# Attention output computed channel-major, with the softmax denominator broadcast through a diagonal matmul

A Trainium2 kernel in raw Bass, reviewed for correctness before it was run.

## The reference

~~~python
import jax, jax.numpy as jnp
from jax import lax
import numpy as np
D_MODEL = 1024
BATCH = 1
SEQ = 1024
DEPTH = 2
N_META = 16
CONV_CH = 512
CONV_K = 31
ATT_HEADS = 8
HEAD_DIM = 64
ATT_WIDTH = ATT_HEADS * HEAD_DIM
IDX_HEADS = 8
IDX_DIM = 64
TOPK_MAX = 256
Q_BLOCK = 128
ROPE_THETA = 10000.0
AB_SPLIT_WIDTHS = (CONV_CH, CONV_CH, ATT_WIDTH, ATT_WIDTH, ATT_WIDTH, IDX_HEADS * IDX_DIM, IDX_DIM, IDX_HEADS)
RNN_WIDTH = 1280
RNN_BLOCKS = 10
RNN_BLOCK_W = RNN_WIDTH // RNN_BLOCKS
RNN_CONV_K = 4
RG_C = 8.0
N_GROUPS = 4
EXPERTS_PER_GROUP = 8
N_EXPERTS = N_GROUPS * EXPERTS_PER_GROUP
TOP_K_INNER = 2
D_EXPERT = 512
EXPERT_BLOCK = 128
LN_EPS = 1e-5
DN_ALPHA = (2 * DEPTH) ** 0.25
DN_BETA = (8 * DEPTH) ** -0.25
N_EVEN = (DEPTH + 1) // 2
N_ODD = DEPTH // 2
kernel_name = 'hybrid_conv_dsa_rglru_hmoe'
def layer_norm(x, g, b):
    xf = x.astype(jnp.float32)
    mu = jnp.mean(xf, axis=-1, keepdims=True)
    var = jnp.mean(jnp.square(xf - mu), axis=-1, keepdims=True)
    y = (xf - mu) * lax.rsqrt(var + LN_EPS) * g.astype(jnp.float32) + b.astype(jnp.float32)
    return y.astype(x.dtype)
def causal_depthwise_conv(x, w, b):
    width, ch = w.shape
    y = lax.conv_general_dilated(x, w[:, None, :].astype(x.dtype), window_strides=(1,),
                                 padding=[(width - 1, 0)], dimension_numbers=('NWC', 'WIO', 'NWC'),
                                 feature_group_count=ch)
    return y + b.astype(x.dtype)
def rope(t, pos):
    d = t.shape[-1]
    half = d // 2
    inv_freq = ROPE_THETA ** (-2.0 * jnp.arange(half, dtype=jnp.float32) / d)
    ang = pos.astype(jnp.float32)[:, None] * inv_freq[None, :]
    cos = jnp.cos(ang)[None, :, None, :]
    sin = jnp.sin(ang)[None, :, None, :]
    t1 = t[..., :half].astype(jnp.float32)
    t2 = t[..., half:].astype(jnp.float32)
    return jnp.concatenate([t1 * cos - t2 * sin, t1 * sin + t2 * cos], axis=-1).astype(t.dtype)
def sparse_index_attention(q, k, v, qi, ki, wi, topk):
    bsz, length = q.shape[:2]
    n_blocks = -(-length // Q_BLOCK)
    padded = n_blocks * Q_BLOCK
    def pad(t):
        return jnp.pad(t, [(0, 0), (0, padded - length)] + [(0, 0)] * (t.ndim - 2))
    q, k, v, qi, ki, wi = (pad(t) for t in (q, k, v, qi, ki, wi))
    key_pos = jnp.arange(padded)
    ki32 = ki.astype(jnp.float32)
    take = jax.vmap(lambda t, i: t[i])
    def to_blocks(t):
        return jnp.moveaxis(t.reshape((bsz, n_blocks, Q_BLOCK) + t.shape[2:]), 1, 0)
    def block(args):
        qb, qib, wib, qpos = args
        logits = jnp.einsum('bqhd,bsd->bqhs', qib.astype(jnp.float32), ki32) * (IDX_DIM ** -0.5)
        score = jnp.einsum('bqhs,bqh->bqs', jax.nn.relu(logits), wib.astype(jnp.float32))
        score = jnp.where((key_pos[None, :] <= qpos[:, None])[None], score, -jnp.inf)
        _, idx = lax.top_k(score, topk)
        valid = idx <= qpos[None, :, None]
        k_sel = take(k, idx)
        v_sel = take(v, idx)
        s = jnp.einsum('bqhd,bqkhd->bqhk', qb.astype(jnp.float32), k_sel.astype(jnp.float32)) * (HEAD_DIM ** -0.5)
        p = jax.nn.softmax(jnp.where(valid[:, :, None, :], s, -jnp.inf), axis=-1)
        return jnp.einsum('bqhk,bqkhd->bqhd', p, v_sel.astype(jnp.float32)).astype(qb.dtype)
    out = lax.map(block, (to_blocks(q), to_blocks(qi), to_blocks(wi), key_pos.reshape(n_blocks, Q_BLOCK)))
    return jnp.moveaxis(out, 0, 1).reshape(bsz, padded, ATT_HEADS, HEAD_DIM)[:, :length]
def conv_sparse_attn_mixer(h, pos, n_keys, w_in, conv_w, conv_b, ln_g, ln_b, w_out):
    bsz, length, _ = h.shape
    offsets = np.cumsum(AB_SPLIT_WIDTHS)[:-1].tolist()
    a_val, a_gate, q, k, v, qi, ki, wi = jnp.split(h @ w_in, offsets, axis=-1)
    a = a_val * jax.nn.sigmoid(a_gate)
    a = jax.nn.silu(layer_norm(causal_depthwise_conv(a, conv_w, conv_b), ln_g, ln_b))
    q = rope(q.reshape(bsz, length, ATT_HEADS, HEAD_DIM), pos)
    k = rope(k.reshape(bsz, length, ATT_HEADS, HEAD_DIM), pos)
    v = v.reshape(bsz, length, ATT_HEADS, HEAD_DIM)
    qi = rope(qi.reshape(bsz, length, IDX_HEADS, IDX_DIM), pos)
    ki = rope(ki[:, :, None, :], pos)[:, :, 0]
    wi = wi * (IDX_HEADS ** -0.5)
    topk = min(TOPK_MAX, n_keys // 4)
    o = sparse_index_attention(q, k, v, qi, ki, wi, topk).reshape(bsz, length, ATT_WIDTH)
    return jnp.concatenate([a, o], axis=-1) @ w_out
def rg_lru(xr, w_a, b_a, w_x, b_x, lam):
    bsz, length, width = xr.shape
    xb = xr.reshape(bsz, length, RNN_BLOCKS, RNN_BLOCK_W)
    r = jax.nn.sigmoid(jnp.einsum('blnc,ncd->blnd', xb, w_a).reshape(bsz, length, width) + b_a).astype(jnp.float32)
    i = jax.nn.sigmoid(jnp.einsum('blnc,ncd->blnd', xb, w_x).reshape(bsz, length, width) + b_x).astype(jnp.float32)
    log_a = -RG_C * r * jax.nn.softplus(-lam.astype(jnp.float32))
    a = jnp.exp(log_a)
    u = jnp.sqrt(-jnp.expm1(2.0 * log_a)) * (i * xr.astype(jnp.float32))
    def combine(left, right):
        a1, b1 = left
        a2, b2 = right
        return a1 * a2, a2 * b1 + b2
    _, hs = lax.associative_scan(combine, (a, u), axis=1)
    return hs.astype(xr.dtype)
def rglru_mixer(h, w_in, conv_w, conv_b, w_a, b_a, w_x, b_x, lam, w_out):
    gate, xr = jnp.split(h @ w_in, 2, axis=-1)
    xr = causal_depthwise_conv(xr, conv_w, conv_b)
    y = rg_lru(xr, w_a, b_a, w_x, b_x, lam)
    return (jax.nn.gelu(gate) * y) @ w_out
def grouped_expert_ffn(xf, eid, w_gate, w_up, w_down):
    n_tok, d = xf.shape
    n_pairs = eid.shape[0]
    n_exp = w_gate.shape[0]
    order = jnp.argsort(eid)
    e_sorted = eid[order]
    counts = jnp.bincount(eid, length=n_exp)
    padded = (counts + EXPERT_BLOCK - 1) // EXPERT_BLOCK * EXPERT_BLOCK
    start = jnp.cumsum(counts) - counts
    pend = jnp.cumsum(padded)
    pstart = pend - padded
    dest = (pstart[e_sorted] + jnp.arange(n_pairs) - start[e_sorted]).astype(jnp.int32)
    n_blocks = -(-(n_pairs + n_exp * (EXPERT_BLOCK - 1)) // EXPERT_BLOCK)
    cap = n_blocks * EXPERT_BLOCK
    tok = jnp.full((cap,), n_tok, jnp.int32).at[dest].set((order // TOP_K_INNER).astype(jnp.int32))
    block_expert = jnp.minimum(jnp.searchsorted(pend, jnp.arange(n_blocks) * EXPERT_BLOCK, side='right'), n_exp - 1)
    x_pad = jnp.concatenate([xf, jnp.zeros((1, d), xf.dtype)], axis=0)
    xb = x_pad[tok].reshape(n_blocks, EXPERT_BLOCK, d)
    def run(args):
        xblk, e = args
        return (jax.nn.silu(xblk @ w_gate[e]) * (xblk @ w_up[e])) @ w_down[e]
    yb = lax.map(run, (xb, block_expert)).reshape(cap, d)
    slot_of_pair = jnp.zeros((n_pairs,), jnp.int32).at[order].set(dest)
    return yb[slot_of_pair]
def hierarchical_moe(h, wg, bg, we, be, w_gate, w_up, w_down):
    bsz, length, d = h.shape
    n_tok = bsz * length
    xf = h.reshape(n_tok, d)
    g_prob = jax.nn.softmax((xf @ wg + bg).astype(jnp.float32), axis=-1)
    g_p, g_idx = lax.top_k(g_prob, 1)
    e_logits = (xf @ we + be).astype(jnp.float32).reshape(n_tok, N_GROUPS, EXPERTS_PER_GROUP)
    e_logits = jnp.take_along_axis(e_logits, g_idx[:, :, None], axis=1)[:, 0]
    e_top, e_idx = lax.top_k(e_logits, TOP_K_INNER)
    gate = g_p * jax.nn.softmax(e_top, axis=-1)
    expert = (g_idx * EXPERTS_PER_GROUP + e_idx).reshape(-1)
    y_pairs = grouped_expert_ffn(xf, expert, w_gate, w_up, w_down).reshape(n_tok, TOP_K_INNER, d)
    y = jnp.einsum('nkd,nk->nd', y_pairs, gate.astype(y_pairs.dtype))
    return y.reshape(bsz, length, d)
def setup_inputs(seed: int = 0) -> dict:
    key = jax.random.key(seed)
    it = iter(jax.random.split(key, 32))
    def nrm(shape, scale):
        return jax.random.normal(next(it), shape, jnp.float32) * scale
    in_ab = int(sum(AB_SPLIT_WIDTHS))
    a0 = jax.random.uniform(next(it), (N_ODD, RNN_WIDTH), jnp.float32, minval=0.9, maxval=0.999)
    s = a0 ** (1.0 / RG_C)
    lam = jnp.log(s) - jnp.log1p(-s)
    return {
        'x': nrm((BATCH, SEQ, D_MODEL), 1.0),
        'meta_tokens': nrm((N_META, D_MODEL), 1.0),
        'ab_w_in': nrm((N_EVEN, D_MODEL, in_ab), D_MODEL ** -0.5),
        'ab_conv_w': nrm((N_EVEN, CONV_K, CONV_CH), CONV_K ** -0.5),
        'ab_conv_b': nrm((N_EVEN, CONV_CH), 0.02),
        'ab_ln_g': 1.0 + nrm((N_EVEN, CONV_CH), 0.02),
        'ab_ln_b': nrm((N_EVEN, CONV_CH), 0.02),
        'ab_w_out': nrm((N_EVEN, CONV_CH + ATT_WIDTH, D_MODEL), (CONV_CH + ATT_WIDTH) ** -0.5 * DN_BETA),
        'c_w_in': nrm((N_ODD, D_MODEL, 2 * RNN_WIDTH), D_MODEL ** -0.5),
        'c_conv_w': nrm((N_ODD, RNN_CONV_K, RNN_WIDTH), RNN_CONV_K ** -0.5),
        'c_conv_b': nrm((N_ODD, RNN_WIDTH), 0.02),
        'c_gate_a_w': nrm((N_ODD, RNN_BLOCKS, RNN_BLOCK_W, RNN_BLOCK_W), RNN_BLOCK_W ** -0.5),
        'c_gate_a_b': nrm((N_ODD, RNN_WIDTH), 0.02),
        'c_gate_x_w': nrm((N_ODD, RNN_BLOCKS, RNN_BLOCK_W, RNN_BLOCK_W), RNN_BLOCK_W ** -0.5),
        'c_gate_x_b': nrm((N_ODD, RNN_WIDTH), 0.02),
        'c_lambda': lam,
        'c_w_out': nrm((N_ODD, RNN_WIDTH, D_MODEL), RNN_WIDTH ** -0.5 * DN_BETA),
        'moe_router_group_w': nrm((DEPTH, D_MODEL, N_GROUPS), D_MODEL ** -0.5),
        'moe_router_group_b': nrm((DEPTH, N_GROUPS), 0.01),
        'moe_router_expert_w': nrm((DEPTH, D_MODEL, N_EXPERTS), D_MODEL ** -0.5),
        'moe_router_expert_b': nrm((DEPTH, N_EXPERTS), 0.01),
        'moe_w_gate': nrm((DEPTH, N_EXPERTS, D_MODEL, D_EXPERT), D_MODEL ** -0.5),
        'moe_w_up': nrm((DEPTH, N_EXPERTS, D_MODEL, D_EXPERT), D_MODEL ** -0.5),
        'moe_w_down': nrm((DEPTH, N_EXPERTS, D_EXPERT, D_MODEL), D_EXPERT ** -0.5 * DN_BETA),
        'ln_mix_g': 1.0 + nrm((DEPTH, D_MODEL), 0.02),
        'ln_mix_b': nrm((DEPTH, D_MODEL), 0.02),
        'ln_ffn_g': 1.0 + nrm((DEPTH, D_MODEL), 0.02),
        'ln_ffn_b': nrm((DEPTH, D_MODEL), 0.02),
    }
def reference(x, meta_tokens, ab_w_in, ab_conv_w, ab_conv_b, ab_ln_g, ab_ln_b, ab_w_out,
              c_w_in, c_conv_w, c_conv_b, c_gate_a_w, c_gate_a_b, c_gate_x_w, c_gate_x_b, c_lambda, c_w_out,
              moe_router_group_w, moe_router_group_b, moe_router_expert_w, moe_router_expert_b,
              moe_w_gate, moe_w_up, moe_w_down, ln_mix_g, ln_mix_b, ln_ffn_g, ln_ffn_b):
    bsz, seq, d = x.shape
    meta = jnp.broadcast_to(meta_tokens[None].astype(x.dtype), (bsz, N_META, d))
    h = jnp.concatenate([meta, x], axis=1)
    pos = jnp.arange(N_META + seq)
    for layer in range(DEPTH):
        j = layer // 2
        if layer % 2 == 0:
            m = conv_sparse_attn_mixer(h, pos, seq, ab_w_in[j], ab_conv_w[j], ab_conv_b[j],
                                       ab_ln_g[j], ab_ln_b[j], ab_w_out[j])
        else:
            m = rglru_mixer(h, c_w_in[j], c_conv_w[j], c_conv_b[j], c_gate_a_w[j], c_gate_a_b[j],
                            c_gate_x_w[j], c_gate_x_b[j], c_lambda[j], c_w_out[j])
        h = layer_norm(DN_ALPHA * h + m, ln_mix_g[layer], ln_mix_b[layer])
        f = hierarchical_moe(h, moe_router_group_w[layer], moe_router_group_b[layer],
                             moe_router_expert_w[layer], moe_router_expert_b[layer],
                             moe_w_gate[layer], moe_w_up[layer], moe_w_down[layer])
        h = layer_norm(DN_ALPHA * h + f, ln_ffn_g[layer], ln_ffn_b[layer])
    return h[:, N_META:]
_drawn_inputs = setup_inputs
def setup_inputs(seed=0):
    import zlib
    import numpy as np
    out = dict(_drawn_inputs(seed))
    spreads = {}
    factors = {'ab_conv_b': 4.657,
     'ab_ln_g': 6.657,
     'ab_ln_b': 7.095,
     'c_gate_a_b': 33.95,
     'c_gate_x_b': 8.0,
     'moe_router_group_b': 6.628,
     'moe_router_expert_b': 7.085}
    for name, (base, spread) in spreads.items():
        noise = np.random.default_rng([zlib.crc32(name.encode()), seed]).standard_normal(out[name].shape)
        drawn = base * np.exp(spread * noise) if base else spread * noise
        out[name] = __import__('jax').numpy.asarray(drawn.astype(out[name].dtype))
    for name, factor in factors.items():
        out[name] = (out[name] * factor).astype(out[name].dtype)
    return out
~~~

## The kernel before

This version passed the check below.

Parts that the change does not touch are left out, as marked.

~~~python
from contextlib import ExitStack
import numpy as np
import concourse.bass as bass
from concourse import mybir
ALU = mybir.AluOpType
ACT = mybir.ActivationFunctionType
F32 = mybir.dt.float32
F32R = mybir.dt.float32r
I32 = mybir.dt.int32
U32 = mybir.dt.uint32
X = mybir.AxisListType.X
P = 128
D = 1024
KC = D // P
META = 16
SEQ = 1024
T = META + SEQ
TP = 1044
TC = TP // 3
NB = 1 + SEQ // P
CONV_CH, CONV_K = 512, 31
CT = CONV_CH // P
HEADS, HD = 8, 64
TOPK = 256
VW = HEADS * HD + HEADS
RNN = 1280
RT = RNN // P
RCONV = 4
NG, EPG, NE = 4, 8, 32
FE = 512
MAXB = -(-(2 * T + NE * (P - 1)) // P)
SLOTS = MAXB * P
ALPHA = float(4 ** 0.25)
EPS = 1e-5
NEG = -1.0e30
GLU_PAIRS = 4
INDEX_PAIRS = GLU_PAIRS + 3
PAIRS = INDEX_PAIRS + 4
ROT_PAIRS = PAIRS - GLU_PAIRS
ROT_QI, ROT_KI, ROT_Q, ROT_K = 0, 2, 3, 5
KEY_BITS = 32
EARLY_BITS = 13
C_ID, C_TRI, C_ONE, C_CAUSAL, C_I32, C_IB = 0, 128, 256, 384, 512, 544
C_ALL = C_IB + MAXB
def tok0(b):
    return 0 if b == 0 else META + P * (b - 1)
def toks(b):
# ... lines 48 to 61 left out
class Ctx:
# ... lines 63 to 73 left out
    def sb(self, name, shape, dtype=F32):
        return self.stack.enter_context(self.nc.sbuf_tensor(name, shape, dtype))
    def ps(self, name, shape):
        return self.stack.enter_context(self.nc.psum_tensor(name, shape, F32))
    def sem(self, name):
        self.sems.append(self.nc.alloc_semaphore(name))
# ... lines 80 to 120 left out
STORE_INC = 4 * 16
def project_pairs(nc, name, hT_hi, hT_lo, w_d, pair0, loops, act_step, step, steps, store=None, extra=None,
                  on_pool=False, beside=None):
    with Ctx(nc) as c:
# ... lines 125 to 166 left out
        def _(act):
            def split_hi(p, s):
                act.wait_ge(w_loaded[s], 16 * p + 16)
                if not (isinstance(p, int) and p == 0):
# ... lines 171 to 185 left out
            for s in range(2):
                take(len(loops) - 1, n_pairs - 1, s)
        def lows_and_steps(eng):
            def split_lo(p, s):
                eng.wait_ge(hi_done[s], p + 1)
                eng.tensor_tensor(w_lo[:, s, :], raw[:, s, :], w_hi[:, s, :].bitcast(F32), ALU.subtract
                                  ).then_inc(lo_done[s], 1)
            def work(kind, p, steps0):
                for s in range(2):
                    eng.wait_ge(taken[s], p + 2)
                if kind == len(loops) - 1 and store is not None:
                    eng.wait_ge(stored, (p - store0) * STORE_INC + STORE_INC)
                ch = Chain(eng, chain, steps0)
                step(eng, ch, kind, stage, tmp, p).then_inc(used, 1)
                assert ch.n == steps[kind]
            eng.sem_inc(used, 1)
            for s in range(2):
                split_lo(0, s)
            base = 0
            for kind, (a, b) in enumerate(loops):
                last = b == n_pairs
                with eng.Fori(a, b - last) as p:
                    for s in range(2):
                        split_lo(p + 1, s)
                    work(kind, p, (p - a) * steps[kind] + base)
                base += (b - last - a) * steps[kind]
            work(len(loops) - 1, n_pairs - 1, base)
        if on_pool:
            @block.gpsimd
# ... lines 215 to 224 left out
        def _(pe):
            with pe.Fori(0, n_pairs) as p:
                for s in range(2):
                    pe.wait_ge(lo_done[s], p + 1)
                    pe.wait_ge(taken[s], p + 1)
                    for j in range(3):
                        for k in range(KC):
                            a, m = slice(k * P, (k + 1) * P), slice(j * TC, (j + 1) * TC)
                            last = mm3(pe, ps[s][:, j, 0:TC], (w_hi[:, s, a], w_lo[:, s, a]),
                                       (hT_hi[:, k, m], hT_lo[:, k, m]), k == 0, k == KC - 1)
                    last.then_inc(mm_done[s], 1)
def rotary_pairs(nc, name, hT_hi, hT_lo, w_pairs_d, pair0, loops, cs, rot_d, rot0, glu=None, **kw):
    rot_kind = len(loops) - 1
    def extra(c):
        return {"u": c.sb(name + "_u", [P, 2, TP]), "ro": c.sb(name + "_ro", [P, 2, TP])}
# ... lines 240 to 243 left out
    def act_step(act, kind, stage, ps, s, p):
        fn = ACT.Sigmoid if kind != rot_kind and s == 0 else ACT.Copy
        return act.activation(stage[:, s, :].rearrange("p (j n) -> p j n", j=3), ps[:, :, 0:TC], fn)
    def step(eng, ch, kind, stage, t, p):
# ... lines 248 to 258 left out
def project_v(nc, hT_hi, hT_lo, wv_d, v):
    half = VW // 2
    with Ctx(nc) as c:
# ... lines 262 to 279 left out
        def _(pe):
            for b in range(NB):
                if b >= 2:
                    pe.wait_ge(taken, b - 1)
                m, n = slice(tok0(b), tok0(b) + toks(b)), toks(b)
                for k in range(KC):
                    if b == 0:
                        pe.wait_ge(lo_done, k + 1)
                    for j in range(2):
                        a = slice(j * half, (j + 1) * half)
                        last = mm3(pe, ps[b % 2][0:n, j, 0:half], (hT_hi[:, k, m], hT_lo[:, k, m]),
                                   (hi[:, k, a], lo[:, k, a]), k == 0, k == KC - 1)
# ... lines 292 to 303 left out
WIDTH = [tok0(b) + toks(b) for b in range(NB)]
AT = [sum(WIDTH[:b]) for b in range(NB + 1)]
PICKED = [b for b in range(NB) if WIDTH[b] > TOPK]
NPICK = len(PICKED)
# ... lines 308 to 311 left out
def index_scores(nc, const, rot_d, v, score):
    with Ctx(nc) as c:
        qi, ki_hi, ki_lo = c.sb("qi", [P, HEADS, TP], F32R), c.sb("ki_hi", [P, TP], F32R), c.sb("ki_lo", [P, TP], F32R)
        wi = c.sb("wi", [P, NB, HEADS])
        relu_out = c.sb("relu_out", [P, 2, TP])
        ps = [c.ps(f"ix_ps{s}", [P, 3 * 512]) for s in range(2)]
        k_loaded, hi_done, hi_copied, lo_done = (c.sem(n) for n in ("ki_loaded", "ix_hi", "ix_copied", "ix_lo"))
        q_loaded = [c.sem(f"qi_loaded{i}") for i in range(HEADS // 2)]
        mm_done, relu_done, add_done, chain = (c.sem(n) for n in ("ix_mm", "ix_relu", "ix_add", "ix_chain"))
        block = c.block()
        raw = ki_lo[:].bitcast(F32)
        @block.sync
        def _(sp):
            for p0 in (0, 64):
                sp.dma_start(raw[p0:p0 + 64, :], head_rows(rot_d, ROT_KI, (0, 1))[:, 0, :]).then_inc(k_loaded, 16)
            for h in range(0, HEADS, 2):
                for p0 in (0, 64):
                    sp.dma_start(qi[p0:p0 + 64, h:h + 2, :].bitcast(F32), head_rows(rot_d, ROT_QI, (h, 2))
                                 ).then_inc(q_loaded[h // 2], 16)
        @block.tensor
        def _(pe):
            pe.wait_ge(lo_done, HEADS + 1)
            pe.wait_ge(hi_copied, HEADS)
            for b in range(NB):
                for h in range(HEADS):
                    n = b * HEADS + h
                    if n >= 2:
                        pe.wait_ge(relu_done, n - 1)
                    for a, w in cut(WIDTH[b]):
                        o, q = ps[n % 2][0:toks(b), a:a + w], qi[:, h, tok0(b):tok0(b) + toks(b)]
                        pe.matmul(o, q, ki_hi[:, a:a + w], start=True, stop=False)
                        last = pe.matmul(o, q, ki_lo[:, a:a + w], start=False, stop=True)
                    last.then_inc(mm_done, 1)
        @block.scalar
        def _(act):
            act.wait_ge(k_loaded, 32)
            act.activation(ki_hi[:], raw[:], ACT.Copy).then_inc(hi_done, 1)
            for h in range(HEADS):
                act.wait_ge(q_loaded[h // 2], 32)
                if h >= 2:
# ... lines 352 to 354 left out
            for b in range(NB):
                for h in range(HEADS):
                    n = b * HEADS + h
                    act.wait_ge(mm_done, n + 1)
                    if n >= 2:
# ... lines 360 to 363 left out
        def _(dve):
            ch = Chain(dve, chain)
            dve.wait_ge(hi_done, 1)
            dve.tensor_tensor(ki_lo[:], raw[:], ki_hi[:].bitcast(F32), ALU.subtract).then_inc(lo_done, 1)
            for h in range(HEADS):
                dve.wait_ge(q_loaded[h // 2], 32)
                dve.tensor_copy(qi[0:64, h, :], qi[0:64, h, :].bitcast(F32)).then_inc(hi_copied, 1)
# ... lines 371 to 373 left out
            for b in range(NB):
                n = toks(b)
                ins = dve.tensor_scalar(wi[0:n, b, :], v[0:n, b, HEADS * HD:VW], float(np.float32(HEADS ** -0.5)),
                                        HD ** -0.5, ALU.mult, ALU.mult)
            ch.link(ins)
            for b in range(NB):
                q, s = toks(b), score[0:toks(b), AT[b]:AT[b] + WIDTH[b]]
                for h in range(HEADS):
                    n = b * HEADS + h
                    dve.wait_ge(relu_done, n + 1)
                    r, w = relu_out[0:q, n % 2, 0:WIDTH[b]], wi[0:q, b, h:h + 1]
                    if h == 0:
                        dve.tensor_scalar(s, r, w, None, ALU.mult).then_inc(add_done, 1)
                    else:
                        dve.wait_ge(add_done, n)
                        dve.scalar_tensor_tensor(s, r, w, s, ALU.mult, ALU.add).then_inc(add_done, 1)
                dve.wait_ge(add_done, (b + 1) * HEADS)
                own = score[0:q, AT[b] + tok0(b):AT[b] + WIDTH[b]]
                ch.link(dve.tensor_tensor(own, own, const[0:q, C_CAUSAL:C_CAUSAL + q], ALU.add))
class Keys:
# ... lines 394 to 404 left out
    def find(self, ch, counted, bits, score, junk):
        dve, steps = ch.eng, 7
        k, c, keep = self.key[:, 0:NPICK], self.cand[:, 0:NPICK], self.keep[:, 0:NPICK]
        with dve.Fori(0, bits) as i:
            lp = Chain(dve, ch.sem, ch.n + i * steps)
            lp.link(dve.tensor_tensor(c, k, self.bit[:, 0:1].broadcast_to([P, NPICK]), ALU.bitwise_or))
            self.floats(lp.link, dve, c)
            for n, b in enumerate(PICKED):
                ins = dve.tensor_scalar(junk[:, 0:WIDTH[b]], score[:, AT[b]:AT[b] + WIDTH[b]],
                                        self.flo[:, n:n + 1].bitcast(F32), 0.0, ALU.is_ge, ALU.add,
# ... lines 415 to 421 left out
            lp.link(dve.copy_predicated(k, keep, c))
            assert lp.n == steps
        ch.n += bits * steps
def conv_and_select(nc, const, cw, glu, score, keys, zero_slots):
    with Ctx(nc) as d:
# ... lines 427 to 429 left out
        DR = 4
# ... lines 431 to 452 left out
        def _(pool):
            pool.memset(zeros[:], 0.0).then_inc(zero_set, 1)
            for n in range(CT * CONV_K):
                t, j = divmod(n, CONV_K)
                if n >= DR:
                    pool.wait_ge(conv_mm, n - DR + 1)
                pool.tensor_scalar(diag[:, n % DR, :], const[:, C_ID:C_ID + P], cw[:, t, j:j + 1], None, ALU.mult
                                   ).then_inc(diag_done, 1)
        @block.scalar
        def _(act):
            for t in range(CT):
                act.wait_ge(conv_mm, CONV_K * (t + 1))
                act.activation(glu[:, t, 0:TP].rearrange("p (i n) -> p i n", i=3),
                               ps[t % 2][:, :].rearrange("p (i n) -> p i n", i=3)[:, :, 0:TC], ACT.Identity,
                               bias=cw[:, t, CONV_K:CONV_K + 1]).then_inc(conv_done, 1)
            act.wait_ge(conv_done, CT)
        @block.vector
        def _(dve):
            ch = Chain(dve, chain)
            ch.link(dve.memset(one_row[:], 1.0))
            keys.find(ch, counted, KEY_BITS - EARLY_BITS, score, junk)
            keys.floats(ch.link, dve, keys.key[:, 0:NPICK])
            for b in range(NB):
                q, s = toks(b), score[0:toks(b), AT[b]:AT[b] + WIDTH[b]]
                if b in PICKED:
                    n = PICKED.index(b)
                    thr, nd = keys.flo[:, n:n + 1].bitcast(F32), keys.need[:, n:n + 1].bitcast(F32)
                    above = keys.cnt[:, n:n + 1].bitcast(F32)
                    gt, eq, cum = junk[:, 0:WIDTH[b]], junk2[:, 0:WIDTH[b]], cum_[:, 0:WIDTH[b]]
                    dve.tensor_scalar(eq, s, thr, None, ALU.is_equal)
                    ch.link(dve.tensor_scalar(gt, s, thr, 0.0, ALU.is_gt, ALU.add, accum_out=above))
                    dve.tensor_scalar(nd, above, -1.0, float(TOPK), ALU.mult, ALU.add)
                    ch.link(dve.tensor_tensor_scan(cum, one_row[:, 0:WIDTH[b]], eq, 0.0, ALU.mult, ALU.add))
                    ch.link(dve.scalar_tensor_tensor(eq, cum, nd, eq, ALU.is_le, ALU.mult))
                    ch.link(dve.tensor_tensor(gt, gt, eq, ALU.add))
                    ch.link(dve.tensor_scalar(s, gt, -1.0, -NEG, ALU.add, ALU.mult))
                else:
                    ch.link(dve.memset(s, 0.0))
                own = score[0:q, AT[b] + tok0(b):AT[b] + WIDTH[b]]
                ch.link(dve.tensor_tensor(own, own, const[0:q, C_CAUSAL:C_CAUSAL + q], ALU.add))
def attention(nc, rot_d, const, v, score, oT):
    steps = [(h, b) for h in range(HEADS) for b in range(NB)]
    N = len(steps)
    with Ctx(nc) as d:
        raw = d.sb("qk_raw", [P, 2, TP])
        qs, k_hi, k_lo = (d.sb(n, [P, 2, TP], F32R) for n in ("q_hi_lo", "k_hi", "k_lo"))
        sm, pr = d.sb("sm", [P, 2, T]), d.sb("pr", [P, 2, T])
        pT = d.sb("pT", [P, 2, NB * P])
        o = d.sb("o", [P, NB, P])
        mx, nmx, den, rden = (d.sb(n, [P, 2]) for n in ("mx", "nmx", "den", "rden"))
        s_ps, t_ps = d.ps("s_ps", [P, 3 * 512]), d.ps("t_ps", [P, 3 * 512])
        o_ps, ot_ps = d.ps("o_ps", [P, 512]), d.ps("ot_ps", [P, 512])
        loaded, hi_done, lo_done = d.sem("qk_loaded"), d.sem("qk_hi"), d.sem("qk_lo")
        s_mm, s_read, exp_done, t_mm, t_taken, pv_mm, o_done, ot_mm, ot_done, mx_done, rden_done = (
            d.sem(n) for n in ("s_mm", "s_read", "exp_done", "t_mm", "t_taken", "pv_mm", "o_done", "ot_mm",
                               "ot_done", "mx_done", "rden_done"))
        block = d.block()
        turned_out = [n for n, (h, b) in enumerate(steps) if h % 2]
        @block.sync
        def _(sp):
            for h in range(HEADS):
                if h:
                    sp.wait_ge(lo_done, 2 * h)
                for j, row in enumerate((ROT_Q, ROT_K)):
                    for p0 in (0, 64):
                        sp.dma_start(raw[p0:p0 + 64, j, :], head_rows(rot_d, row, (h, 1))[:, 0, :]).then_inc(loaded, 16)
            sp.wait_ge(loaded, 64 * HEADS)
        @block.tensor
        def _(pe):
            def turn_out(pe, n):
                i, b = turned_out.index(n), steps[n][1]
                pe.wait_ge(o_done, n + 1)
                if i:
                    pe.wait_ge(ot_done, i)
                pe.transpose(ot_ps[:, 0:toks(b)], o[0:toks(b), b, :], const[0:toks(b), C_ID:C_ID + toks(b)]).then_inc(ot_mm, 1)
            def scores(n):
                h, b = steps[n]
                if b == 0:
                    pe.wait_ge(lo_done, 2 * h + 2)
                if n:
                    pe.wait_ge(s_read, n)
                for a, w in cut(WIDTH[b]):
                    out, q = s_ps[0:toks(b), a:a + w], qs[:, h % 2, tok0(b):tok0(b) + toks(b)]
                    pe.matmul(out, q, k_hi[:, h % 2, a:a + w], start=True, stop=False)
                    last = pe.matmul(out, q, k_lo[:, h % 2, a:a + w], start=False, stop=True)
                last.then_inc(s_mm, 1)
            def turned(n):
                b = steps[n][1]
                q = toks(b)
                pe.wait_ge(exp_done, n + 1)
                if n:
                    pe.wait_ge(t_taken, n)
                for j in range(b + 1):
                    last = pe.transpose(t_ps[0:toks(j), j * P:j * P + q], pr[0:q, n % 2, tok0(j):tok0(j) + toks(j)],
                                        const[0:q, C_ID:C_ID + q])
                last.then_inc(t_mm, 1)
            scores(0)
            scores(1)
            turned(0)
            for n in range(N):
                h, b = steps[n]
                q = toks(b)
                if n + 2 < N:
                    scores(n + 2)
                if n + 1 < N:
                    turned(n + 1)
                pe.wait_ge(t_taken, n + 1)
                if n:
                    pe.wait_ge(o_done, n)
                for j in range(b + 1):
                    last = pe.matmul(o_ps[0:q, 0:HD], pT[0:toks(j), n % 2, j * P:j * P + q],
                                     v[0:toks(j), j, h * HD:(h + 1) * HD], start=(j == 0), stop=(j == b))
                last.then_inc(pv_mm, 1)
                if n - 1 in turned_out:
                    turn_out(pe, n - 1)
            turn_out(pe, N - 1)
        @block.scalar
        def _(act):
            def split_hi(h, j):
                act.wait_ge(loaded, 64 * (h + 1))
                if h >= 2:
                    act.wait_ge(s_mm, (h - 1) * NB)
                act.activation((qs, k_hi)[j][:, h % 2, :], raw[:, j, :], ACT.Copy).then_inc(hi_done, 1)
            def exps(n):
                q, w = toks(steps[n][1]), WIDTH[steps[n][1]]
                act.wait_ge(mx_done, n + 1)
                if n >= 2:
                    act.wait_ge(t_mm, n - 1)
                    act.wait_ge(rden_done, n - 1)
                act.activation(pr[0:q, n % 2, 0:w], sm[0:q, n % 2, 0:w], ACT.Exp, bias=nmx[0:q, n % 2:n % 2 + 1],
                               scale=HD ** -0.5, accum_out=den[0:q, n % 2:n % 2 + 1]).then_inc(exp_done, 1)
            for j in range(2):
                split_hi(0, j)
            exps(0)
            exps(1)
            for n in range(N):
                h, b = steps[n]
                q = toks(b)
                act.wait_ge(t_mm, n + 1)
                if n >= 2:
                    act.wait_ge(pv_mm, n - 1)
                ins = act.activation(pT[0:META, n % 2, 0:q], t_ps[0:META, 0:q], ACT.Copy)
                if b:
                    ins = act.activation(pT[:, n % 2, P:(b + 1) * P], t_ps[:, P:(b + 1) * P], ACT.Copy)
                ins.then_inc(t_taken, 1)
                if n + 2 < N:
                    exps(n + 2)
                if h + 1 < HEADS and b in (1, 2):
                    split_hi(h + 1, b - 1)
        @block.vector
        def _(dve):
            def take_out(dve, n):
                h, b = steps[n]
                dve.wait_ge(ot_mm, turned_out.index(n) + 1)
                dve.tensor_copy(oT[:, h // 2, tok0(b):tok0(b) + toks(b)], ot_ps[:, 0:toks(b)]).then_inc(ot_done, 1)
            def split_lo(h, j):
                dve.wait_ge(hi_done, 2 * h + j + 1)
                s, rows = h % 2, (slice(64, P), slice(0, P))[j]
                hi, lo = ((qs, qs), (k_hi, k_lo))[j]
                dve.tensor_tensor(lo[rows, s, :], raw[rows, j, :], hi[rows, s, :].bitcast(F32), ALU.subtract
                                  ).then_inc(lo_done, 1)
            def biased(n):
                b = steps[n][1]
                q, w = toks(b), WIDTH[b]
                dve.wait_ge(s_mm, n + 1)
                if n >= 2:
                    dve.wait_ge(exp_done, n - 1)
                i = slice(n % 2, n % 2 + 1)
                dve.tensor_tensor_reduce(sm[0:q, n % 2, 0:w], s_ps[0:q, 0:w], score[0:q, AT[b]:AT[b] + w], 1.0,
                                         -3.0e38, ALU.add, ALU.max, mx[0:q, i]).then_inc(s_read, 1)
                dve.wait_ge(s_read, n + 1)
                dve.tensor_scalar(nmx[0:q, i], mx[0:q, i], -HD ** -0.5, None, ALU.mult).then_inc(mx_done, 1)
            for j in range(2):
                split_lo(0, j)
            biased(0)
            biased(1)
            for n in range(N):
                h, b = steps[n]
                q, i = toks(b), slice(n % 2, n % 2 + 1)
                if n + 2 < N:
                    biased(n + 2)
                dve.wait_ge(exp_done, n + 1)
                dve.reciprocal(rden[0:q, i], den[0:q, i]).then_inc(rden_done, 1)
                dve.wait_ge(rden_done, n + 1)
                dve.wait_ge(pv_mm, n + 1)
                if h >= 2 and h % 2 == 0:
                    dve.wait_ge(ot_mm, (h // 2 - 1) * NB + b + 1)
                dve.tensor_scalar(o[0:q, b, (h % 2) * HD:(h % 2 + 1) * HD], o_ps[0:q, 0:HD], rden[0:q, i], None, ALU.mult
                                  ).then_inc(o_done, 1)
                if n - 1 in turned_out:
                    take_out(dve, n - 1)
                if h + 1 < HEADS and b in (1, 2):
                    split_lo(h + 1, b - 1)
            take_out(dve, N - 1)
            dve.wait_ge(ot_done, len(turned_out))
def conv_norm(nc, const, conv, lnp, aT):
    parts = [(j * TC, min(TC, T - j * TC)) for j in range(3)]
    with Ctx(nc) as c:
        cen, sq = c.sb("cen", [P, CT, T]), c.sb("sq", [P, CT, T])
        std, rstd = c.sb("std", [P, T]), c.sb("rstd", [P, T])
        mu_ps, var_ps = c.ps("mu_ps", [P, 3, 512]), c.ps("var_ps", [P, 3, 512])
        mm, step, act_step, chain = c.sem("cn_mm"), c.sem("cn_dve"), c.sem("cn_act"), c.sem("cn_chain")
        var_done = c.sem("cn_var")
        block = c.block()
        @block.tensor
        def _(pe):
            for src, ps, need in ((conv, mu_ps, None), (sq, var_ps, CT)):
                if need:
                    pe.wait_ge(act_step, need)
                for j, (a, w) in enumerate(parts):
                    for t in range(CT):
                        last = pe.matmul(ps[:, j, 0:w], const[:, C_ONE:C_ONE + P], src[:, t, a:a + w],
                                         start=(t == 0), stop=(t == CT - 1))
                last.then_inc(mm, 1)
        @block.vector
        def _(dve):
            ch = Chain(dve, chain)
            dve.wait_ge(mm, 1)
            for j, (a, w) in enumerate(parts):
                ins = dve.tensor_scalar(std[:, a:a + w], mu_ps[:, j, 0:w], 1.0 / CONV_CH, None, ALU.mult)
            ch.link(ins)
            for t in range(CT):
                dve.tensor_tensor(cen[:, t, :], conv[:, t, 0:T], std[:, :], ALU.subtract).then_inc(step, 1)
            dve.wait_ge(mm, 2)
            dve.wait_ge(step, CT)
            for j, (a, w) in enumerate(parts):
                ins = dve.tensor_scalar(rstd[:, a:a + w], var_ps[:, j, 0:w], 1.0 / CONV_CH, EPS, ALU.mult, ALU.add)
            ch.link(ins)
            dve.sem_inc(var_done, 1)
            dve.wait_ge(act_step, CT + 1)
            ch.link(dve.reciprocal(rstd[:, :], std[:, :]))
            for t in range(CT):
                dve.tensor_tensor(conv[:, t, 0:T], cen[:, t, :], rstd[:, :], ALU.mult).then_inc(step, 1)
        @block.scalar
        def _(act):
            for t in range(CT):
                act.wait_ge(step, t + 1)
                act.activation(sq[:, t, :], cen[:, t, :], ACT.Square).then_inc(act_step, 1)
            for t in range(CT):
                if t == 0:
# ... lines 693 to 698 left out
LN_STEPS = 6
# ... lines 700 to 713 left out
def mix_out(nc, name, const, srcs, w_d, resid_d, gb_d, wr_d, rb_d, h_d, logits, first):
    K = sum(n for _, n in srcs)
    src_tiles, k0 = [], 0
    for arr, n in srcs:
        src_tiles.append((arr, n, slice(k0, k0 + n)))
        k0 += n
    with Ctx(nc) as c:
# ... lines 721 to 729 left out
        p_loaded, r_loaded = c.sem(name + "_pl"), c.sem(name + "_rl")
        w_hi_done, w_lo_done, x_hi_done, x_lo_done, mm, normed, stored, t_mm, t_taken, l_mm, l_done, chain, res_used = (
            c.sem(name + n) for n in ("_whd", "_wld", "_xhd", "_xld", "_mm", "_nd", "_sd", "_tm", "_tt", "_lm", "_ld", "_ch", "_ru"))
        block = c.block()
        blocks, row0 = list(range(first, NB)), tok0(first)
        @block.sync
        def _(sp):
# ... lines 737 to 740 left out
            for k in range(K):
                if k >= 2:
                    sp.wait_ge(w_lo_done, k - 1)
                sp.dma_start(raw[:, k % 2, :], w_d[k * P:(k + 1) * P, :]).then_inc(loaded[k % 2], 16)
            for n, b in enumerate(blocks):
                if n:
                    sp.wait_ge(res_used, n)
                sp.dma_start(res[0:toks(b), :], resid_d[tok0(b):tok0(b) + toks(b), :]).then_inc(r_loaded, 16)
        @block.gpsimd
        def _(pool):
            for n, b in enumerate(blocks):
                pool.wait_ge(normed, n + 1)
                pool.dma_start(h_d[tok0(b) - row0:tok0(b) - row0 + toks(b), :], h[0:toks(b), :]).then_inc(stored, 16)
            pool.wait_ge(stored, 16 * len(blocks))
        @block.scalar
        def _(act):
            def split(n):
# ... lines 758 to 760 left out
                for arr, m, ks in src_tiles:
                    ins = act.activation(x_hi[:, n % 2, ks, 0:toks(b)], arr[:, 0:m, tok0(b):tok0(b) + toks(b)], ACT.Copy)
                ins.then_inc(x_hi_done, 1)
            split(0)
# ... lines 765 to 767 left out
            split(1)
            for n, b in enumerate(blocks):
                layer_norm_root(act, stat, toks(b), var_done, root_done, n + 1)
                if n + 2 < len(blocks):
                    split(n + 2)
                act.wait_ge(t_mm, n + 1)
                if n:
                    act.wait_ge(l_mm, n)
                act.activation(hT[:, :, 0:toks(b)], t_ps[:].rearrange("p a (j n) -> p (a j) n", j=4)[:, :, 0:toks(b)],
                               ACT.Copy).then_inc(t_taken, 1)
        @block.vector
        def _(dve):
            def split(n):
                b = blocks[n]
                dve.wait_ge(x_hi_done, n + 1)
                for arr, m, ks in src_tiles:
                    ins = dve.tensor_tensor(x_lo[:, n % 2, ks, 0:toks(b)], arr[:, 0:m, tok0(b):tok0(b) + toks(b)],
                                            x_hi[:, n % 2, ks, 0:toks(b)].bitcast(F32), ALU.subtract)
                ins.then_inc(x_lo_done, 1)
# ... lines 787 to 793 left out
            def add_bias(n):
                q = toks(blocks[n])
                dve.wait_ge(l_mm, n + 1)
                dve.tensor_tensor(logits[0:q, blocks[n], :], l_ps[0:q, 0:NG + NE], rb[0:q, :], ALU.add).then_inc(l_done, 1)
            for n, b in enumerate(blocks):
                q = toks(b)
                ch = Chain(dve, chain, n * LN_STEPS)
# ... lines 801 to 804 left out
                if n:
                    dve.wait_ge(stored, 16 * n)
                    dve.wait_ge(t_mm, n)
                layer_norm_rows(dve, ch, res, stat, gb, q, h, var_done, root_done, n + 1).then_inc(normed, 1)
                assert ch.n == LN_STEPS
                dve.wait_ge(normed, n + 1)
                dve.sem_inc(res_used, 1)
                if n + 2 < len(blocks):
                    split(n + 2)
                if n:
                    add_bias(n - 1)
            add_bias(len(blocks) - 1)
            dve.wait_ge(l_done, len(blocks))
        @block.tensor
        def _(pe):
            def product(n):
# ... lines 821 to 824 left out
                for k in range(K):
                    if n == 0:
                        pe.wait_ge(w_lo_done, k + 1)
                    for j in range(2):
                        a = slice(512 * j, 512 * j + 512)
                        last = mm3(pe, y_ps2[n % 2][0:q, j, :], (x_hi[:, n % 2, k, 0:q], x_lo[:, n % 2, k, 0:q]),
                                   (w_hi[:, k, a], w_lo[:, k, a]), k == 0, k == K - 1)
                last.then_inc(mm, 1)
            def router(n):
                q = toks(blocks[n])
                pe.wait_ge(t_taken, n + 1)
                if n:
                    pe.wait_ge(l_done, n)
# ... lines 838 to 841 left out
            pe.wait_ge(p_loaded, 64)
            for n, b in enumerate(blocks):
                q = toks(b)
                if n + 1 < len(blocks):
                    product(n + 1)
                if n:
                    router(n - 1)
                pe.wait_ge(normed, n + 1)
                if n:
                    pe.wait_ge(t_taken, n)
                for k in range(KC):
                    last = pe.transpose(t_ps[:, k // 4, (k % 4) * P:(k % 4) * P + q], h[0:q, k * P:(k + 1) * P],
                                        const[0:q, C_ID:C_ID + q])
                last.then_inc(t_mm, 1)
            router(len(blocks) - 1)
def route(nc, name, const, logits, tok_ids, gates, dest, meta_i, idx, table_d, first):
    nb = NB - first
    B = slice(first, NB)
    with Ctx(nc) as c:
# ... lines 861 to 879 left out
        def _(dve):
# ... lines 881 to 903 left out
            for g in range(NG):
                s = slice(g * EPG, (g + 1) * EPG)
                ins = dve.tensor_tensor(e1[:, B, s], logits[:, B, NG + g * EPG:NG + (g + 1) * EPG],
                                        g_eq[:, B, g:g + 1].broadcast_to([P, nb, EPG]), ALU.add)
# ... lines 908 to 955 left out
        def _(pe):
            pe.wait_ge(routed, 3)
            src = both[:, B, :].rearrange("p b e -> p (b e)")
            pe.matmul(ps[0][:, 0:nb * NE], const[:, C_TRI:C_TRI + P], src, start=True, stop=True)
            pe.matmul(ps[1][:, 0:nb * NE], const[:, C_ONE:C_ONE + P], src, start=True, stop=True).then_inc(mm, 1)
        @block.gpsimd
        def _(pool):
# ... lines 963 to 977 left out
def experts(nc, name, const, h_d, y_d, idx, meta_i, wg_d, wu_d, wd_d):
    CH = 2048
    NCH = 6
# ... lines 981 to 1143 left out
def combine(nc, name, const, gates, dest, y_d, h_d, gb_d, out_d, hT_hi, hT_lo, first, out0):
    STEPS = 3 + LN_STEPS - 1
    blocks = list(range(first, NB))
    with Ctx(nc) as c:
# ... lines 1148 to 1168 left out
        def store(sp, n):
            b = blocks[n]
            sp.wait_ge(normed, n + 1)
            sp.dma_start(out_d[tok0(b) - out0:tok0(b) - out0 + toks(b), :], o[0:toks(b), n % 2, :]).then_inc(st[n % 2], 16)
        @block.sync
        def _(sp):
            for j in range(2):
                sp.dma_start(gb[:, j, :], gb_d[j:j + 1, :].broadcast_to([P, D])).then_inc(p_l, 16)
            for n, b in enumerate(blocks):
                if n >= 2:
                    sp.wait_ge(normed, n - 1)
                sp.dma_start(r[0:toks(b), n % 2, :], h_d[tok0(b) - out0:tok0(b) - out0 + toks(b), :]).then_inc(r_l[n % 2], 16)
                if n:
                    store(sp, n - 1)
            store(sp, len(blocks) - 1)
            for s in range(2):
                sp.wait_ge(st[s], 16 * len(blocks[s::2]))
        def tv(n, q):
            return t_ps[n % 2][:].rearrange("p a (j n) -> p (a j) n", j=4)[:, :, 0:q]
# ... lines 1188 to 1193 left out
        def _(dve):
            dve.wait_ge(p_l, 32)
            for n, b in enumerate(blocks):
# ... lines 1197 to 1204 left out
                if n >= 2:
                    dve.wait_ge(st[s], 16 * (n // 2))
                    if hT_hi is not None:
                        dve.wait_ge(t_mm, n - 1)
                layer_norm_rows(dve, ch, r[:, s, :], stat, gb, q, o[:, s, :], var_done, root_done, n + 1).then_inc(normed, 1)
                assert ch.n == STEPS
# ... lines 1211 to 1213 left out
            if hT_hi is not None:
                lo(dve, len(blocks) - 1)
                dve.wait_ge(lo_d, len(blocks))
        @block.scalar
        def _(act):
            for n, b in enumerate(blocks):
                q = toks(b)
                layer_norm_root(act, stat, q, var_done, root_done, n + 1)
                if hT_hi is not None:
                    act.wait_ge(t_mm, n + 1)
                    act.activation(hT_hi[:, :, tok0(b):tok0(b) + q], tv(n, q), ACT.Copy).then_inc(hi_d, 1)
        if hT_hi is not None:
            @block.tensor
            def _(pe):
                for n, b in enumerate(blocks):
# ... lines 1229 to 1232 left out
                    for k in range(KC):
                        last = pe.transpose(t_ps[n % 2][:, k // 4, (k % 4) * P:(k % 4) * P + q], o[0:q, n % 2, k * P:(k + 1) * P],
                                            const[0:q, C_ID:C_ID + q])
                    last.then_inc(t_mm, 1)
def project_odd(nc, hT_hi, hT_lo, w_pairs_d, xr, gate):
    def act_step(act, kind, stage, ps, s, p):
# ... lines 1239 to 1244 left out
def recurrence(nc, xr, gate, wab_d, rp, yg):
    B_A, B_X, LAM, CB, CW = 0, RT, 2 * RT, 3 * RT, 4 * RT
# ... lines 1247 to 1334 left out
def trunk(nc, A, out):
    dram = lambda n, s, d=F32: nc.dram_tensor(n, s, d).ap()
# ... lines 1337 to 1412 left out
def lay_out(i):
# ... lines 1414 to 1426 left out
    pairs += rotary(qi) + [tuple(np.tile(ki[:, 32 * half:32 * half + 32], (1, 4)) for half in range(2))] + rotary(q) + rotary(k)
# ... lines 1428 to 1449 left out
    A = {
        "hT": hT.reshape(KC, P, TP), "h0": h0, "w_even": w_even, "cos": np.tile(np.cos(ang), (4, 1)), "sin": np.tile(np.sin(ang), (4, 1)),
# ... lines 1452 to 1466 left out
def kernel(**inputs):
# ... lines 1468 to 1471 left out
    aps = {k: nc.dram_tensor("in_" + k, v.shape, mybir.dt.from_np(v.dtype), kind="ExternalInput").ap() for k, v in arrays.items()}
    out = nc.dram_tensor("out", (SEQ, D), F32, kind="ExternalOutput").ap()
# ... lines 1474 to 1477 left out
~~~

## The change

The change makes the probability-times-value product come out already transposed: `v` for a pair of heads becomes the stationary operand and `pT` the moving one, so the per-block output transpose and the staging tile `o` disappear. The reciprocal denominators are put on a diagonal (`rdiag`) and multiplied by a ones matrix, which spreads them over the channel partitions. VectorE then copies the spread reciprocals from PSUM to `rsum` and multiplies the other PSUM result by them straight into `oT`. The freed PSUM bank double-buffers `o_ps`, and the hi/lo split of the next head moves from blocks 1 and 2 to blocks 4 and 5.

~~~diff
--- before.py
+++ after.py
@@ -497,18 +497,18 @@
         raw = d.sb("qk_raw", [P, 2, TP])
         qs, k_hi, k_lo = (d.sb(n, [P, 2, TP], F32R) for n in ("q_hi_lo", "k_hi", "k_lo"))
         sm, pr = d.sb("sm", [P, 2, T]), d.sb("pr", [P, 2, T])
         pT = d.sb("pT", [P, 2, NB * P])
-        o = d.sb("o", [P, NB, P])
+        rdiag = d.sb("rdiag", [P, 2, P])
         mx, nmx, den, rden = (d.sb(n, [P, 2]) for n in ("mx", "nmx", "den", "rden"))
         s_ps, t_ps = d.ps("s_ps", [P, 3 * 512]), d.ps("t_ps", [P, 3 * 512])
-        o_ps, ot_ps = d.ps("o_ps", [P, 512]), d.ps("ot_ps", [P, 512])
+        o_ps = d.ps("o_ps", [P, 2, 512])
+        rsum, rcopied = d.sb("rsum", [P, P]), d.sem("rcopied")
         loaded, hi_done, lo_done = d.sem("qk_loaded"), d.sem("qk_hi"), d.sem("qk_lo")
-        s_mm, s_read, exp_done, t_mm, t_taken, pv_mm, o_done, ot_mm, ot_done, mx_done, rden_done = (
-            d.sem(n) for n in ("s_mm", "s_read", "exp_done", "t_mm", "t_taken", "pv_mm", "o_done", "ot_mm",
-                               "ot_done", "mx_done", "rden_done"))
+        s_mm, s_read, exp_done, t_mm, t_taken, pv_mm, o_done, mx_done, rden_done, rdiag_done = (
+            d.sem(n) for n in ("s_mm", "s_read", "exp_done", "t_mm", "t_taken", "pv_mm", "o_done", "mx_done",
+                               "rden_done", "rdiag_done"))
         block = d.block()
-        turned_out = [n for n, (h, b) in enumerate(steps) if h % 2]
         @block.sync
         def _(sp):
             for h in range(HEADS):
                 if h:
@@ -518,14 +518,8 @@
                         sp.dma_start(raw[p0:p0 + 64, j, :], head_rows(rot_d, row, (h, 1))[:, 0, :]).then_inc(loaded, 16)
             sp.wait_ge(loaded, 64 * HEADS)
         @block.tensor
         def _(pe):
-            def turn_out(pe, n):
-                i, b = turned_out.index(n), steps[n][1]
-                pe.wait_ge(o_done, n + 1)
-                if i:
-                    pe.wait_ge(ot_done, i)
-                pe.transpose(ot_ps[:, 0:toks(b)], o[0:toks(b), b, :], const[0:toks(b), C_ID:C_ID + toks(b)]).then_inc(ot_mm, 1)
             def scores(n):
                 h, b = steps[n]
                 if b == 0:
                     pe.wait_ge(lo_done, 2 * h + 2)
@@ -556,17 +550,16 @@
                     scores(n + 2)
                 if n + 1 < N:
                     turned(n + 1)
                 pe.wait_ge(t_taken, n + 1)
-                if n:
-                    pe.wait_ge(o_done, n)
+                if n >= 2:
+                    pe.wait_ge(o_done, n - 1)
                 for j in range(b + 1):
-                    last = pe.matmul(o_ps[0:q, 0:HD], pT[0:toks(j), n % 2, j * P:j * P + q],
-                                     v[0:toks(j), j, h * HD:(h + 1) * HD], start=(j == 0), stop=(j == b))
-                last.then_inc(pv_mm, 1)
-                if n - 1 in turned_out:
-                    turn_out(pe, n - 1)
-            turn_out(pe, N - 1)
+                    pe.matmul(o_ps[:, n % 2, 0:q], v[0:toks(j), j, (h // 2) * P:(h // 2 + 1) * P],
+                              pT[0:toks(j), n % 2, j * P:j * P + q], start=(j == 0), stop=(j == b))
+                pe.wait_ge(rdiag_done, n + 1)
+                pe.matmul(o_ps[:, n % 2, P:P + q], const[0:q, C_ONE:C_ONE + P], rdiag[0:q, n % 2, 0:q],
+                          start=True, stop=True).then_inc(pv_mm, 1)
         @block.scalar
         def _(act):
             def split_hi(h, j):
                 act.wait_ge(loaded, 64 * (h + 1))
@@ -596,16 +589,20 @@
                     ins = act.activation(pT[:, n % 2, P:(b + 1) * P], t_ps[:, P:(b + 1) * P], ACT.Copy)
                 ins.then_inc(t_taken, 1)
                 if n + 2 < N:
                     exps(n + 2)
-                if h + 1 < HEADS and b in (1, 2):
-                    split_hi(h + 1, b - 1)
+                if h + 1 < HEADS and b in (4, 5):
+                    split_hi(h + 1, b - 4)
         @block.vector
         def _(dve):
-            def take_out(dve, n):
+            def take_out(n):
                 h, b = steps[n]
-                dve.wait_ge(ot_mm, turned_out.index(n) + 1)
-                dve.tensor_copy(oT[:, h // 2, tok0(b):tok0(b) + toks(b)], ot_ps[:, 0:toks(b)]).then_inc(ot_done, 1)
+                rows, q = slice((h % 2) * HD, (h % 2 + 1) * HD), toks(b)
+                dve.wait_ge(pv_mm, n + 1)
+                dve.tensor_copy(rsum[rows, 0:q], o_ps[rows, n % 2, P:P + q]).then_inc(rcopied, 1)
+                dve.wait_ge(rcopied, n + 1)
+                dve.tensor_tensor(oT[rows, h // 2, tok0(b):tok0(b) + q], o_ps[rows, n % 2, 0:q], rsum[rows, 0:q],
+                                  ALU.mult).then_inc(o_done, 1)
             def split_lo(h, j):
                 dve.wait_ge(hi_done, 2 * h + j + 1)
                 s, rows = h % 2, (slice(64, P), slice(0, P))[j]
                 hi, lo = ((qs, qs), (k_hi, k_lo))[j]
@@ -633,19 +630,18 @@
                     biased(n + 2)
                 dve.wait_ge(exp_done, n + 1)
                 dve.reciprocal(rden[0:q, i], den[0:q, i]).then_inc(rden_done, 1)
                 dve.wait_ge(rden_done, n + 1)
-                dve.wait_ge(pv_mm, n + 1)
-                if h >= 2 and h % 2 == 0:
-                    dve.wait_ge(ot_mm, (h // 2 - 1) * NB + b + 1)
-                dve.tensor_scalar(o[0:q, b, (h % 2) * HD:(h % 2 + 1) * HD], o_ps[0:q, 0:HD], rden[0:q, i], None, ALU.mult
-                                  ).then_inc(o_done, 1)
-                if n - 1 in turned_out:
-                    take_out(dve, n - 1)
-                if h + 1 < HEADS and b in (1, 2):
-                    split_lo(h + 1, b - 1)
-            take_out(dve, N - 1)
-            dve.wait_ge(ot_done, len(turned_out))
+                if n >= 2:
+                    dve.wait_ge(pv_mm, n - 1)
+                dve.tensor_scalar(rdiag[0:q, n % 2, 0:q], const[0:q, C_ID:C_ID + q], rden[0:q, i], None, ALU.mult
+                                  ).then_inc(rdiag_done, 1)
+                if n:
+                    take_out(n - 1)
+                if h + 1 < HEADS and b in (4, 5):
+                    split_lo(h + 1, b - 4)
+            take_out(N - 1)
+            dve.wait_ge(o_done, N)
 def conv_norm(nc, const, conv, lnp, aT):
     parts = [(j * TC, min(TC, T - j * TC)) for j in range(3)]
     with Ctx(nc) as c:
         cen, sq = c.sb("cen", [P, CT, T]), c.sb("sq", [P, CT, T])
~~~

## The check

The check is the build for the chip, then a run in the instruction-level simulator with its race detector on. The run must end, and the outputs must be finite and agree with the reference within bounds. The ways it can end:

A. it passes
B. a data race: two accesses to the same memory (SBUF, PSUM or DRAM) that nothing orders, a PSUM bank conflict among them
C. a semaphore race: a wait that different increments can meet, or an increment or clear that is not ordered with a wait and can change what the wait sees
D. deadlock or hang: instructions wait on each other for ever, whether the build finds the cycle, the simulator stops, or the run times out
E. NaN or inf turns up in an output or on the way
F. wrong values: finite, but they differ from the reference by more than the check allows
G. a read of memory that was never written or still holds another tile's data, or an access out of bounds
H. the build refuses the kernel: no space, an operand or instruction that the hardware rules do not allow, or a check of the builder such as low-precision accumulation
I. the chip stops the program with an error

## The review, before the run

**Layout.** `v[0:toks(j), j, (h // 2) * P:(h // 2 + 1) * P]` is [keys, 128 channels] and `pT[...]` is [keys, q], so the output is [128 channels, q]. Head h occupies rows `(h % 2) * HD` onward, the same rows of `oT` as before. The largest column used is 512, inside VW = 520. The other head's 64 rows are finite and ignored. All operands stay fp32.

**Denominator.** The identity times `rden` is a diagonal, and ones-transposed times it gives `rden` of each query on every partition. For block 0, q = 16 and both operands are cut to 16 rows. `conv_norm` already uses `C_ONE` as a ones matrix. The denominator is at least about 1, so 0·rden is 0.

**PSUM space and bits.** Three banks for `s_ps`, three for `t_ps` and two for `o_ps` make eight, as before. The ones matmul starts a second group in the bank of the finished PV group. The Trainium skill's PSUM page says such a start clears bits and leaves data, and the PV group has already stopped. The transposes in `turned` already share banks in this way.

**`o_ps` reuse.** PE writes slot n%2 after `pe.wait_ge(o_done, n - 1)`, which means `take_out(n-2)` has finished. DVE reads after `pv_mm >= n + 1`, which fires on the ones matmul, the last writer. Meanwhile PE works in the other bank.

**`rdiag` reuse.** DVE overwrites slot n%2 after `pv_mm >= n - 1`, so the ones matmul of n-2 is done. PE reads after `rdiag_done >= n + 1`.

**`rden`, `den`, `pT`.** `rdiag` of n-2 precedes `pv_mm` n-1, which `take_out(n-2)` awaits in trip n-1, before the reciprocal of trip n. ACT still waits `rden_done` for `den` and `pv_mm` for `pT`.

**Deadlock.** In trip n, PE needs `s_read` n+2 (DVE trip n-1), `exp_done` n+2 (ACT trip n-1), `t_taken` n+1 (ACT trip n), `o_done` n-1 (DVE trip n-1) and `rdiag_done` n+1 (DVE trip n). Before `rdiag`, DVE trip n needs only `scores(n+2)`, which PE issued earlier in the same trip, plus `exp_done` n+1 and `pv_mm` n-1. `take_out(n-1)` needs PE trip n-1. ACT trip n needs `t_mm` n+1, `pv_mm` n-1, `rden_done` n+1 (DVE trip n) and `biased(n+2)`. There is no cycle, and the tail `take_out(N-1)` is met by `pv_mm` = 72.

**Moved split.** PE first needs the next head at trip (h,7), through `scores(n+2)`, and the split ends at (h,5). Its buffer is protected by `s_mm >= h*NB`. The raw load for that head waits on `lo_done` from the previous head, so it is already released.

**Semaphores.** `o_done`, `rcopied` and `rdiag_done` each have one incrementing engine and count to 72. The final `dve.wait_ge(o_done, N)` covers every write of `oT`.

**DVE operand rules.** The multiply takes one PSUM input and one SBUF input, `rsum`, both starting at the same partition (0 or 64). The read of `rsum` after the copy is guarded by `rcopied`.

**Least trusted place: `rsum`, a single buffer.** The copy of `take_out(n+1)` overwrites what the multiply of `take_out(n)` read. In ordinary trips a reciprocal and its `rden_done` wait stand between them, so in-order DVE completion settles it.

Between `take_out(N-2)` and `take_out(N-1)` nothing waits on `o_done` 71. `pv_mm` 72 implies only `o_done` 70 and `rdiag_done` 72, both issued before that multiply. What remains is a write after a read, both on DVE and in program order. `Keys.find` appears to overwrite `junk` once per picked block, and only seven links cover the whole step. Whether the passing kernel relies on same-engine order for these overwrites is left open here. A later write overtaking an earlier read on this in-order engine is not expected to be reported.

Chances: A 0.85, B 0.07, C 0.01, D 0.02, E 0.01, F 0.02, G 0.01, H 0.01, I 0.00.

Forecast: A

## The result

The version failed with a data race.

~~~text
RaceCondition: Single-core race (core 0)
WRITE(rsum) without proper synchronization with prior op READ(rsum) which is DVE instruction #1193, but this WRITE is only synchronized with DVE instructions through #1192.
Prior Instruction I-6548 : DVE TensorTensor wait:S[rcopied]>=71 out=[dt.float32@oT_set+270144:[[4160, 64], [1, 128]]] in=[dt.float32@o_ps_set+65536:[[1024, 64], [1, 128]], dt.float32@rsum_set+8192:[[128, 64], [1, 128]]] op=AluOpType.mult  update:S[o_done]++1
Current Instruction I-6550 : DVE TensorCopy wait:S[pv_mm]>=72 out=[dt.float32@rsum_set+8192:[[128, 64], [1, 128]]] in=[dt.float32@o_ps_set+66176:[[1024, 64], [1, 128]]]  update:S[rcopied]++1
~~~

## The repair

A later version passed the same check. Against the failing version:

~~~diff
--- before.py
+++ after.py
@@ -496,19 +496,19 @@
     with Ctx(nc) as d:
         raw = d.sb("qk_raw", [P, 2, TP])
         qs, k_hi, k_lo = (d.sb(n, [P, 2, TP], F32R) for n in ("q_hi_lo", "k_hi", "k_lo"))
         sm, pr = d.sb("sm", [P, 2, T]), d.sb("pr", [P, 2, T])
         pT = d.sb("pT", [P, 2, NB * P])
         rdiag = d.sb("rdiag", [P, 2, P])
         mx, nmx, den, rden = (d.sb(n, [P, 2]) for n in ("mx", "nmx", "den", "rden"))
         s_ps, t_ps = d.ps("s_ps", [P, 3 * 512]), d.ps("t_ps", [P, 3 * 512])
         o_ps = d.ps("o_ps", [P, 2, 512])
-        rsum, rcopied = d.sb("rsum", [P, P]), d.sem("rcopied")
+        rsum, rcopied = d.sb("rsum", [P, 2, P]), d.sem("rcopied")
         loaded, hi_done, lo_done = d.sem("qk_loaded"), d.sem("qk_hi"), d.sem("qk_lo")
         s_mm, s_read, exp_done, t_mm, t_taken, pv_mm, o_done, mx_done, rden_done, rdiag_done = (
             d.sem(n) for n in ("s_mm", "s_read", "exp_done", "t_mm", "t_taken", "pv_mm", "o_done", "mx_done",
                                "rden_done", "rdiag_done"))
         block = d.block()
         @block.sync
         def _(sp):
             for h in range(HEADS):
                 if h:
@@ -592,21 +592,23 @@
                     exps(n + 2)
                 if h + 1 < HEADS and b in (4, 5):
                     split_hi(h + 1, b - 4)
         @block.vector
         def _(dve):
             def take_out(n):
                 h, b = steps[n]
                 rows, q = slice((h % 2) * HD, (h % 2 + 1) * HD), toks(b)
                 dve.wait_ge(pv_mm, n + 1)
-                dve.tensor_copy(rsum[rows, 0:q], o_ps[rows, n % 2, P:P + q]).then_inc(rcopied, 1)
+                if n >= 2:
+                    dve.wait_ge(o_done, n - 1)
+                dve.tensor_copy(rsum[rows, n % 2, 0:q], o_ps[rows, n % 2, P:P + q]).then_inc(rcopied, 1)
                 dve.wait_ge(rcopied, n + 1)
-                dve.tensor_tensor(oT[rows, h // 2, tok0(b):tok0(b) + q], o_ps[rows, n % 2, 0:q], rsum[rows, 0:q],
+                dve.tensor_tensor(oT[rows, h // 2, tok0(b):tok0(b) + q], o_ps[rows, n % 2, 0:q], rsum[rows, n % 2, 0:q],
                                   ALU.mult).then_inc(o_done, 1)
             def split_lo(h, j):
                 dve.wait_ge(hi_done, 2 * h + j + 1)
                 s, rows = h % 2, (slice(64, P), slice(0, P))[j]
                 hi, lo = ((qs, qs), (k_hi, k_lo))[j]
                 dve.tensor_tensor(lo[rows, s, :], raw[rows, j, :], hi[rows, s, :].bitcast(F32), ALU.subtract
                                   ).then_inc(lo_done, 1)
             def biased(n):
                 b = steps[n][1]
~~~

## Which parts matter

Each of these was run through the same check:

- only the part of the repair at lines 505 to 505 (from `rsum, rcopied = d.sb("rsum", [P, P]), d.sem("rcopied")`) of the failing version: was refused by the build ("IndexError: slice (Some(0), Some(16), None) for dimension 1 is out of range [0, 2] for [128, 2, 128] /   line 1380, in trunk: attention(nc, rot_d, const, v, score, oT) /   line 595, in attention: @block.vector")
- only the part of the repair at lines 601 to 603 (from `dve.tensor_copy(rsum[rows, 0:q], o_ps[rows, n % 2, P:P + q]).then_inc(`) of the failing version: was refused by the build ("IndexError: too many indices for AP: access pattern is 2-dimensional, but 3 were indexed /   line 1382, in trunk: attention(nc, rot_d, const, v, score, oT) /   line 595, in attention: @block.vector")

## Why

The fault is in `take_out`, in the single buffer `rsum`. Each call writes it with `dve.tensor_copy(rsum[rows, 0:q], ...)` and then reads it in the multiply that increments `o_done`. Nothing in `take_out` makes the next copy wait for the previous multiply.

The message identifies the pair. The prior instruction waits for `rcopied>=71`, which is `n + 1` for n = 70, head 7 block 7. The offsets agree: `o_ps` +65536 is row 64, slot 0, column 0. `oT` +270144 is row 64 plus 3904, which is 3·1040 + 784, and 784 is the start of block 7. The current instruction waits for `pv_mm>=72`, so n = 71. It reads `o_ps` at +66176, which is row 64, slot 1, column 128. So the copy of `take_out(71)` overwrites what the multiply of `take_out(70)` reads.

In other trips an order exists, though `take_out` does not state it. Between `take_out(n-1)` in trip n and `take_out(n)` in trip n+1, VectorE issues the reciprocal of trip n+1 and executes that trip's wait on `rden_done` (value n + 2) for it. That wait proves the reciprocal has finished, and with it the earlier VectorE work, the multiply included.

After the last trip this is missing. Trip 71 ends with `take_out(70)`. The split is skipped because `h + 1 < HEADS` is false, and `take_out(N - 1)` follows at once.

Its `pv_mm` wait of 72 reaches back to `rdiag_done` 72, an instruction issued before `take_out(70)`, and to `o_done` 70, the multiply of `take_out(69)`. The wait on `rcopied` 71 covers the copy of `take_out(70)`. Nothing waits for `o_done` 71.

That fits a report which knows VectorE complete through #1192 while the multiply is #1193. That #1192 is the copy just before it is inferred from code order, not counted.

The repair gives `rsum` a second slot: `d.sb("rsum", [P, 2, P])`, with both uses indexed by `n % 2`. The copy for n = 71 then writes slot 1, last read by the multiply for n = 69. The multiply for n = 70 reads slot 0. This removes the overlap itself, so it cures the fault and does not merely silence the check.

The added lines `if n >= 2:` and `dve.wait_ge(o_done, n - 1)` state the order for slot reuse. By reading, they repeat an order already there. PE waits `o_done >= n - 1` before the products whose completion raises `pv_mm` to n + 1, and the copy already waits for that value. So the second slot alone should pass (not run).

The part runs do not settle this. The declaration alone, and the edited lines of `take_out` alone, were each refused with an IndexError, because shape and indices must change together. No run had the slots without the new wait.

A smaller alternative keeps one slot and waits `dve.wait_ge(o_done, n)` before the copy when n is at least 1 (not run). It would hold each copy until the previous multiply has completed.

The transposed product, the diagonal matmul, the `o_ps` and `rdiag` slots and the moved split need no change. The repair leaves them as they were and passes.

## On a chip

Harm looks unlikely but nothing shown measures this case. The Trainium skill's "PSUM — Partial Sum Buffer" page calls VectorE's queue strict FIFO, yet its "VectorE: DVE Perf Modes" page warns that the pipeline drain is no visibility fence, and the measurements given with that warning are of a read after a write, not a write after a read. If the copy did overtake the multiply, queries of block 7 in head 7 would be scaled by another block's reciprocals.

## The review in hindsight

The review found the fault and then talked itself out of it. It named `rsum`, the pair `take_out(N-2)` and `take_out(N-1)`, the reciprocal's wait that covers ordinary trips, and the missing wait on `o_done` 71. All of that fits the tool message. It put race at 0.07 and forecast A.

The step that went wrong is "A later write overtaking an earlier read on this in-order engine is not expected to be reported." This was an assumption about the checker, and the one precedent offered for it was `junk` in `Keys.find`. In the lines shown there, `junk` is only an output: each block writes it and nothing reads it between. That is a write after a write, and in the kernel a wait on `counted` or a link stands between each two of them, so it says nothing about an overwrite left to program order.

The sentence "in-order DVE completion settles it" was right for ordinary trips, where it rests on the `rden_done` wait. The review itself saw that the last pair has no such wait. The change double-buffers `o_ps` and `rdiag` and makes each reuse wait on a semaphore; of the buffers the change adds or resizes, `rsum` alone had neither a second slot nor a wait written for its reuse, which was reason to doubt the gap.

## What to carry to other kernels

When a loop hands work to a deferred helper, check the drain call after the loop separately. Waits in the loop body that happened to order a buffer's reuse can be absent there, so two helper calls can run back to back. Here the race detector reported a write after a read on the same engine where no semaphore proved the read finished, so program order was not enough for the check. A precedent whose overwrites have waits between them does not show otherwise.
